# A change to a kernel

A Trainium2 kernel in raw Bass. Each change is traced through the code before it is run; then its result is given, and at the end why.

## The inputs

From the reference program:

~~~python
D_MODEL = 1024
BATCH = 1
SEQ = 256
DEPTH = 2
POOL_WINDOWS = (2, 4, 8, 16)
N_POOL_GROUPS = 4
POOL_GROUP_DIM = 64
POOL_WIDTH = N_POOL_GROUPS * POOL_GROUP_DIM
DIFF_HEADS = 6
DIFF_HEAD_DIM = 64
DIFF_V_DIM = 2 * DIFF_HEAD_DIM
DIFF_QK = 2 * DIFF_HEADS * DIFF_HEAD_DIM
DIFF_WIDTH = DIFF_HEADS * DIFF_V_DIM
DIFF_QBLOCK = 128
CONV_CH = 256
CONV_WIDTH = 31
MOBA_HEADS = 6
MOBA_HEAD_DIM = 128
MOBA_WIDTH = MOBA_HEADS * MOBA_HEAD_DIM
MOBA_BLOCK = 256
MOBA_TOPK = 3
MOBA_QCHUNK = 16
MIX_WIDTH = POOL_WIDTH + DIFF_WIDTH
AB_IN = POOL_WIDTH + 2 * DIFF_QK + DIFF_WIDTH
CD_IN = 2 * CONV_CH + 3 * MOBA_WIDTH
D_FF = -(-8 * D_MODEL // (3 * 256)) * 256
N_AB = (DEPTH + 1) // 2
N_CD = DEPTH // 2
EPS = 1e-6
NEG = -1e30
kernel_name = "hybrid_pool_diffattn_conformer_moba_trunk"
_drawn_inputs = setup_inputs
def setup_inputs(seed: int = 0) -> dict:
    key = jax.random.key(seed)
    ks = jax.random.split(key, 20)
    f32 = jnp.float32
    def nrm(k, shape, s):
        return jax.random.normal(k, shape, f32) * s
    return {
        "x": nrm(ks[0], (BATCH, SEQ, D_MODEL), 1.0),
        "norm_mix_g": 1.0 + nrm(ks[1], (DEPTH, D_MODEL), 0.02),
        "norm_ffn_g": 1.0 + nrm(ks[2], (DEPTH, D_MODEL), 0.02),
        "norm_final_g": 1.0 + nrm(ks[3], (D_MODEL,), 0.02),
        "ab_w_in": nrm(ks[4], (N_AB, D_MODEL, AB_IN), D_MODEL ** -0.5),
        "ab_w_out": nrm(ks[5], (N_AB, MIX_WIDTH, D_MODEL), MIX_WIDTH ** -0.5),
        "pool_w": nrm(ks[6], (N_AB, N_POOL_GROUPS, POOL_GROUP_DIM, POOL_GROUP_DIM), POOL_GROUP_DIM ** -0.5),
        "pool_scale": 1.0 + nrm(ks[7], (N_AB, POOL_WIDTH), 0.02),
        "diff_lambda": nrm(ks[8], (N_AB, 4, DIFF_HEAD_DIM), 0.1),
        "diff_subln_g": 1.0 + nrm(ks[9], (N_AB, DIFF_V_DIM), 0.02),
        "cd_w_in": nrm(ks[10], (N_CD, D_MODEL, CD_IN), D_MODEL ** -0.5),
        "cd_w_out": nrm(ks[11], (N_CD, MIX_WIDTH, D_MODEL), MIX_WIDTH ** -0.5),
        "conv_w": nrm(ks[12], (N_CD, CONV_WIDTH, CONV_CH), CONV_WIDTH ** -0.5),
        "conv_b": nrm(ks[13], (N_CD, CONV_CH), 0.02),
        "conv_ln_g": 1.0 + nrm(ks[14], (N_CD, CONV_CH), 0.02),
        "conv_ln_b": nrm(ks[15], (N_CD, CONV_CH), 0.02),
        "ffn_w_gate": nrm(ks[16], (DEPTH, D_MODEL, D_FF), D_MODEL ** -0.5),
        "ffn_w_up": nrm(ks[17], (DEPTH, D_MODEL, D_FF), D_MODEL ** -0.5),
        "ffn_w_down": nrm(ks[18], (DEPTH, D_FF, D_MODEL), D_FF ** -0.5),
    }
def setup_inputs(seed=0):
    import zlib
    import numpy as np
    out = dict(_drawn_inputs(seed))
    spreads = {}
    factors = {'norm_ffn_g': 3.253,
     'norm_final_g': 3.013,
     'pool_scale': 7.182,
     'diff_subln_g': 3.933,
     'conv_b': 5.781,
     'conv_ln_g': 8.0,
     'conv_ln_b': 8.0}
    for name, (base, spread) in spreads.items():
        noise = np.random.default_rng([zlib.crc32(name.encode()), seed]).standard_normal(out[name].shape)
        drawn = base * np.exp(spread * noise) if base else spread * noise
        out[name] = __import__('jax').numpy.asarray(drawn.astype(out[name].dtype))
    for name, factor in factors.items():
        out[name] = (out[name] * factor).astype(out[name].dtype)
    return out
~~~

## The kernel

This version passes the check below. Parts that the changes do not touch are left out, as marked.

~~~python
import math
from contextlib import ExitStack
import concourse.bass as bass
from concourse import mybir
F32 = mybir.dt.float32
F32R = mybir.dt.float32r
BF16 = mybir.dt.bfloat16
ALU = mybir.AluOpType
ACT = mybir.ActivationFunctionType
AX_X = mybir.AxisListType.X
P = 128
HALVES = 2
EPS = 1e-6
NEG = -1e30
POOL_WINDOWS = (2, 4, 8, 16)
LAM_INIT = 0.8 - 0.6 * math.exp(-0.3 * 0)
IDENT_MADE = 3
MASK_MADE = IDENT_MADE + 3
CONSTS_MADE = MASK_MADE + 1 + sum(1 + (w - 1) for w in POOL_WINDOWS)
CONV_SWISHED = 5
SLAB = 2048
PARTED = 4
# ... lines 23 to 28 stand in the diff
QK_BANKS = (((0, 1), (4, 5), (4, 5)), ((4, 5),) * 3)
Q_FIRST = (0, 3)
R_BANK = 2
SCORE_BANKS = ((0, 1, 2), (0, 1, 2), (6, 4, 5))
PROB_T_BANKS = ((6, 7), (6, 2), (7, 4))
POOL_BANK = 1
OUT_BANK = (3, 7, 5)
Y_BANK = ((3, 7, 6), (3, 7, 7))
def trunk(nc, x, x_cols, norm_mix_g, norm_ffn_g, norm_final_g, params_in, slabs, out):
    SEQ, D = x.shape
    KC = D // P
# ... lines 40 to 44 left out
    HD = 128
    WIDTH = HEADS * HD
    NCH = DFF // 256
    HALFD = D // 2
    assert SEQ == 2 * P and D == 1024 and DFF % 256 == 0 and POOL == 256 and CONV == 256
# ... lines 50 to 53 left out
    SLABS = ffn0[1] + 3 * NCH
    assert slabs.shape[0] == SLABS and params_in.shape[1] == 4 * P + 2 * (TAPS + 4)
# ... lines 56 to 61 left out
    def down_slab(l, i):
        return ffn0[l] + 3 * i + (4 if in_register(i) or i < NCH - 1 else 2)
    ctx = ExitStack()
    with ctx:
        def sb(name, shape, dt=F32):
            return ctx.enter_context(nc.sbuf_tensor(name, shape, dt))
        def sem(name):
            return ctx.enter_context(nc.semaphore(name))
        raw = sb("raw", [P, RAW_SLOTS, SLAB])
        w_hi = sb("w_hi", [P, SLOTS, SLAB], F32R)
        w_lo = sb("w_lo", [P, SLOTS, SLAB], F32R)
        xT_hi = sb("xT_hi", [P, HALVES, KC, P], F32R)
        xT_lo = sb("xT_lo", [P, HALVES, KC, P], F32R)
        yT_hi = sb("yT_hi", [P, HALVES, KC, P], F32R)
        yT_lo = sb("yT_lo", [P, HALVES, KC, P], F32R)
        h = sb("h", [P, HALVES, D])
        xn = sb("xn", [P, D])
        gain = sb("gain", [P, D])
        v = sb("v", [P, HALVES, WIDTH])
        qk_sb = sb("qk_sb", [P, 2, 2, SEQ])
        work = sb("work", [P, 12, P])
        probT = sb("probT", [P, 2, 3, P])
        o_sb = sb("o_sb", [P, HALVES, 2, P])
        branch = sb("branch", [P, 4, TAPS - 1 + SEQ])
        per_count = sb("per_count", [P, 2, SEQ])
        u_sb = sb("u_sb", [P, HALVES, POOL])
        params = sb("params", [P, params_in.shape[1]])
        chan_half = sb("chan_half", [P, 2, 2])
# ... lines 90 to 96 stand in the diff
        meansq = sb("meansq", [P, 4])
        rstd = sb("rstd", [P, 4])
        rmax = sb("rmax", [P, 8])
        nmax = sb("nmax", [P, 8])
        sums = sb("sums", [P, 8])
        coef = sb("coef", [P, 8])
        rsum = sb("rsum", [P, 8])
        osq = sb("osq", [P, 4])
        lam_t = sb("lam_t", [P, 4])
        stats = sb("stats", [P, HALVES, 6])
        mv = sb("mv", [P, HALVES, 2])
        bank = ctx.enter_context(nc.psum_tensor("bank", [P, 8, 512], F32))
# ... lines 109 to 112 left out
        rb = rows[:, 2, :].rearrange("p (n t) -> p n t", n=HALVES)
# ... lines 114 to 122 left out
        tmp_a = work[:, 4:8, :].rearrange("p (n b) k -> p n (b k)", b=2)
        actT_hi = yT_hi[:, :, 0:4, :]
        actT_lo = yT_lo[:, :, 0:4, :]
        UPAD = 16
        u_in = branch[:, 0:2, 0:UPAD + SEQ]
        u_even = branch[:, 2:4, 0:UPAD + SEQ]
        u_odd = xn[:, 0:2 * (UPAD + SEQ)].rearrange("p (b t) -> p b t", b=2)
# ... lines 130 to 135 stand in the diff
        conv_acc = branch[:, 2:4, 0:SEQ]
        x_loaded = [sem(f"x_loaded{i}") for i in range(HALVES)]
        cols_loaded = [sem(f"cols_loaded{i}") for i in range(4)]
        col0_hi = sem("col0_hi")
        cols_hi = sem("cols_hi")
        cols_lo = sem("cols_lo")
        rows_made = sem("rows_made")
# ... lines 143 to 146 left out
        out_stored = sem("out_stored")
        raw_loaded = [sem(f"raw_loaded{i}") for i in range(RAW_SLOTS)]
        first_loaded = [sem(f"first_loaded{i}") for i in range(FIRST_SLABS * FIRST_PARTS)]
        hi_ready = sem("hi_ready")
        lo_ready = sem("lo_ready")
        slab_used = sem("slab_used")
        part_hi = sem("part_hi")
# ... lines 154 to 159 stand in the diff
        pow_done = sem("pow_done")
        normed = sem("normed")
        gain_used = sem("gain_used")
        last_scaled = sem("last_scaled")
        normed_t = sem("normed_t")
        xt_hi = sem("xt_hi")
        xt_lo = sem("xt_lo")
# ... lines 167 to 201 left out
        dve_chain = sem("dve_chain")
        POWS = ([("norm", 0, 0), ("norm", 0, 1)] + [("head", j, 0) for j in range(3)]
                + [("norm", st, hf) for st in (1, 2) for hf in range(2)]
                + [("ln", 0, 0)] + [("norm", st, hf) for st in (3, 4) for hf in range(2)])
        def pow_no(kind, a, b=0):
            return POWS.index((kind, a, b)) + 1
        def slot(s):
            return s % SLOTS
        def norm_no(st, half=0, b=0):
            return 4 * (st - 1) + 2 * half + b
# ... lines 212 to 215 left out
        def _(sp):
            def into_slot(s):
                if in_register(s) or s >= RAW_SLOTS:
                    sp.wait_ge(lo_ready, s - RAW_SLOTS + 1)
            def load(s, static_slot=None):
                t = s if static_slot is None else static_slot
                into_slot(s)
                for c in (slice(0, SLAB // 2), slice(SLAB // 2, SLAB)):
                    sp.dma_start(raw[:, t % RAW_SLOTS, c], slabs[bass.ds(s, 1), :, c].rearrange("o p n -> p (o n)"))\
                        .then_inc(raw_loaded[t % RAW_SLOTS], 16)
            def load_first(s):
                for p in range(FIRST_PARTS):
                    c = slice(p * 512, (p + 1) * 512)
                    sp.dma_start(raw[:, s, c], slabs[s, :, c]).then_inc(first_loaded[FIRST_PARTS * s + p], 16)
                    if s == 0 and p == 1:
                        sp.dma_start(x_rest[:, 2:4, :], cols_of[:, 2:4, :]).then_inc(cols_loaded[2], 16)
                for c0 in range(FIRST_PARTS * 512, SLAB, 256):
                    sp.dma_start(raw[:, s, c0:c0 + 256], slabs[s, :, c0:c0 + 256]).then_inc(raw_loaded[s], 16)
                if s == 0:
                    sp.dma_start(x_rest[:, 4:KC, :], cols_of[:, 4:KC, :]).then_inc(cols_loaded[3], 16)
            def load_gain(st):
                g = [norm_ffn_g[0:1, :], norm_mix_g[1:2, :], norm_ffn_g[1:2, :], norm_final_g][st - 1]
                if st > 1:
                    sp.wait_ge(normed, norm_no(st))
                sp.dma_start(gain[:, :], g.broadcast_to([P, D])).then_inc(gain_loaded, 16)
            def load_mix_in(l):
                for s in range(mix0[l], out0[l]):
# ... lines 243 to 246 left out
                    if s == NAT[0] + 1:
                        load_x()
                        sp.dma_start(params[:, :], params_in).then_inc(params_loaded, 16)
            def load_ffn(l):
# ... lines 251 to 253 left out
                with sp.Fori(2, NCH) as i:
# ... lines 255 to 257 left out
            def load_x():
                sp.wait_ge(cols_lo, KC)
                for half in range(HALVES):
                    sp.dma_start(h[:, half, :], x[half * P:(half + 1) * P, :]).then_inc(x_loaded[half], 16)
            for l in range(2):
                load_mix_in(l)
                load_gain(2 * l + 1)
                for s in range(out0[l], ffn0[l]):
# ... lines 266 to 276 stand in the diff
            made = [0]
            def step(ins):
                made[0] += 1
                ins.then_inc(consts, 1)
                pool.wait_ge(consts, made[0])
            step(nc.gpsimd.memset(power[:, :], -0.5))
            step(nc.gpsimd.memset(ident[:, :], 0.0))
# ... lines 284 to 292 left out
            for g, w in enumerate(POOL_WINDOWS):
                r = slice(64 * (g % 2), 64 * (g % 2) + 64)
# ... lines 295 to 298 left out
            for n, (kind, a, b) in enumerate(POWS):
                pool.wait_ge(pow_asked, n + 1)
                if kind == "norm":
                    o, i, e = rstd[:, b:b + 1], meansq[:, b:b + 1], power[:, 0:1]
                elif kind == "head":
                    o, i, e = osq[:, :], osq[:, :], power[:, :]
                else:
                    o, i, e = rstd[:, 2:4], meansq[:, 2:4], power[:, 0:2]
                nc.gpsimd.tensor_tensor(o, i, e, ALU.pow).then_inc(pow_done, 1)
        @block.scalar
        def _(act):
            A = nc.scalar.activation
            def split_hi(s, static_slot=None, turn=None):
# ... lines 312 to 314 left out
                if static_slot is not None or s >= SLOTS:
                    act.wait_ge(slab_used, s - SLOTS + 1)
                if static_slot is None and s < PARTED:
                    if s >= FIRST_SLABS:
                        part_his(s)
                    c = slice(FIRST_PARTS * 512 if s < FIRST_SLABS else SLAB // 2, SLAB)
                    A(w_hi[:, s, c], raw[:, s % RAW_SLOTS, c], ACT.Copy).then_inc(hi_ready, 1)
                else:
                    A(w_hi[:, t % SLOTS, :], raw[:, t % RAW_SLOTS, :], ACT.Copy).then_inc(hi_ready, 1)
            def part_his(s, p=0):
                if s < FIRST_SLABS:
                    act.wait_ge(first_loaded[FIRST_PARTS * s + p], 16)
                c = slice(p * 512, (p + 1) * 512) if s < FIRST_SLABS else slice(0, SLAB // 2)
                A(w_hi[:, s, c], raw[:, s % RAW_SLOTS, c], ACT.Copy).then_inc(part_hi, 1)
            def cols_his(*ks):
                for k in ks:
                    act.wait_ge(cols_loaded[min(k, 2 + k // 4)], 16)
                    A(xT_hi[:, :, k, :], x_in[k].rearrange("p (n t) -> p n t", n=HALVES), ACT.Copy,
                      scale=gcol[:, k:k + 1]).then_inc(cols_hi, 1)
            def split_his(*slabs):
                for s in slabs:
                    if s < SLABS:
                        split_hi(s)
            def norm_squares(st, half):
                for b in range(2):
                    if st == 0:
                        if b == 0:
                            act.wait_ge(x_loaded[half], 16)
                    else:
                        act.wait_ge(h_added, 4 * (st - 1) + 2 * half + b + 1)
                    if b == 1 or half == 1 or st > 0:
                        act.wait_ge(squared, 4 * st + 2 * half + b)
                    A(xn[:, b * HALFD:(b + 1) * HALFD], h[:, half, b * HALFD:(b + 1) * HALFD], ACT.Square,
                      accum_out=sumsq[:, 2 * half + b:2 * half + b + 1]).then_inc(squared, 1)
            def norm_hi(st, half, blocks=(0, 1)):
                for b in blocks:
                    act.wait_ge(normed_t, norm_no(st, half, b) + 1)
                    A(xT_hi[:, half, 4 * b:4 * b + 4, :].rearrange("p k t -> p (k t)"), bank[:, 6 + b, :],
                      ACT.Copy).then_inc(xt_hi, 1)
            def q_evac(g, sub=0):
                l, j = divmod(g, 3)
                if g == 0:
                    act.wait_ge(*((q_done, 1) if sub == 0 else (slab_used, mix0[0] + NAT[0] + 2)))
                    A(qT[:, sub, :], bank[:, Q_FIRST[sub], 0:SEQ], ACT.Copy).then_inc((q_half, q_copied)[sub], 1)
                    return
                act.wait_ge(q_done, g + 1)
                last = A(qT.rearrange("p s t -> p (s t)"), bank[:, QK_BANKS[l][j][0], :], ACT.Copy)
                if l == 1:
                    act.wait_ge(slab_used, mix0[l] + NAT[l] + 2 * j + 2)
                    last = A(kT.rearrange("p s t -> p (s t)"), bank[:, 5, :], ACT.Copy)
                last.then_inc(q_copied, 1)
            def exps(l, j):
                g, maps = 3 * l + j, 4 if l == 0 else 2
                scale = [rscale[:, 0:1], rscale[:, 1:2]] if l == 0 else [float(HD) ** -0.5] * 2
                b0, *b1 = SCORE_BANKS[j]
                act.wait_ge(nmax_ready, 2 * g + 1)
                for m in range(maps):
                    last = A(p0[:, m, :], bank[:, b0, m * P:(m + 1) * P], ACT.Exp, bias=nmax[:, m:m + 1],
                             scale=scale[0], accum_out=sums[:, m:m + 1])
# ... lines 374 to 381 left out
            def probT_evac(l, j):
                g = 3 * l + j
                for hd in range(1 + l):
                    act.wait_ge(prob_t, 2 * g + hd + 1)
                    A(probT[:, hd, :, :].rearrange("p b q -> p (b q)"), bank[:, PROB_T_BANKS[j][hd], 0:3 * P],
                      ACT.Copy).then_inc(probT_a, 1)
            def o_squares(j):
                act.wait_ge(o_done, j + 1)
                for i in range(4):
                    last = A(o_sb[:, i // 2, i % 2, :], bank[:, OUT_BANK[j], i * P:(i + 1) * P], ACT.Square,
                             accum_out=osq[:, i:i + 1])
                last.then_inc(o_squared, 1)
            def y_hi_evac(l, j):
                act.wait_ge(y_t, 3 * l + j + 1)
                A(yT_hi[:, :, 2 + 2 * j:4 + 2 * j, :],
                  bank[:, Y_BANK[l][j], :].rearrange("p (h k t) -> p h k t", h=2, k=2), ACT.Copy).then_inc(y_hi, 1)
            def mix0_act():
# ... lines 399 to 402 left out
                for half in range(HALVES):
                    act.wait_ge(pow_done, pow_no("norm", 0, half))
                    act.wait_ge(slab_used, 2)
                    A(v[:, half, 0:512], bank[:, 4 + half, :], ACT.Copy, scale=rstd[:, half:half + 1])\
                        .then_inc(nat_copied, 1)
                for half in range(HALVES):
                    act.wait_ge(slab_used, 4)
                    A(u_sb[:, half, :], bank[:, 6 + half, 0:POOL], ACT.Copy, scale=rstd[:, half:half + 1])
                    A(v[:, half, 512:768], bank[:, 6 + half, 256:512], ACT.Copy, scale=rstd[:, half:half + 1])\
                        .then_inc(nat_copied, 1)
                act.wait_ge(rows_t, 1)
                for i in range(2):
                    last = A(rT[:, i, :], bank[:, R_BANK, 0:SEQ], ACT.Copy)
# ... lines 416 to 420 left out
                A(u_in[:, :, UPAD:], bank[:, 6, :].rearrange("p (c t) -> p c t", c=2), ACT.Copy).then_inc(branch_act, 1)
                q_evac(0, 1)
                act.wait_ge(lam_exp, 1)
                A(lam_t[:, 2:4], lam_t[:, 0:2], ACT.Exp).then_inc(lam_exp, 1)
# ... lines 425 to 437 left out
                for c in range(2):
                    A(yT_hi[:, :, c, :], bank[:, POOL_BANK, c * 256:(c + 1) * 256].rearrange("p (h t) -> p h t", h=2),
                      ACT.Copy, scale=chan[:, c, TAPS + 3:TAPS + 4]).then_inc(branch_act, 1)
# ... lines 441 to 449 left out
            def mix1_act():
                m, o, f = mix0[1], out0[1], ffn0[1]
                def gate_tanh(half):
                    act.wait_ge(*((nat_done, 1) if half == 0 else (slab_used, m + 2)))
                    A(tmp_t[:, half, :], bank[:, 4, 256:512], ACT.Tanh, scale=0.5).then_inc(branch_act, 1)
                def v_evac(half):
                    act.wait_ge(*((nat_done, 2) if half == 0 else (slab_used, m + 4)))
                    A(v[:, half, 0:512], bank[:, 5, :], ACT.Copy).then_inc(nat_copied, 1)
                def last_v_evac(half):
                    act.wait_ge(*((nat_done, 3) if half == 0 else (slab_used, m + 5)))
                    A(v[:, half, 512:768], bank[:, 4 + half, 0:256], ACT.Copy).then_inc(nat_copied, 1)
# ... lines 461 to 470 left out
                A(conv_in[:, :, PAD:PAD + SEQ], bank[:, 6, :].rearrange("p (c t) -> p c t", c=2), ACT.Copy,
                  scale=0.5).then_inc(branch_act, 1)
# ... lines 473 to 492 left out
                y_hi_evac(1, 2)
                act.wait_ge(branch_t, 5)
                for c in range(2):
                    A(conv_in[:, c, 0:SEQ], bank[:, 5, c * 256:(c + 1) * 256], ACT.Tanh,
                      bias=chan_half[:, c, 1:2], scale=chan_half[:, c, 0:1]).then_inc(branch_act, 1)
                act.wait_ge(branch_dve, CONV_SWISHED)
# ... lines 499 to 509 stand in the diff
                    if half == 0:
                        act.wait_ge(up_done, NCH * l + i + 1)
                    else:
                        act.wait_ge(slab_used, up_slab(l, i) + 2)
                    A(tmp_t[:, p, :], bank[:, 4 + p, 0:256], ACT.Tanh, scale=0.5).then_inc(tanh_done, 1)
                def at_hi_evac(n, p, ip, half):
                    act.wait_ge(act_t, U + n + 1)
                    A(actT_hi[:, half, 2 * ip:2 * ip + 2, :].rearrange("p k t -> p (k t)"),
                      bank[:, 6 + p, 0:256], ACT.Copy).then_inc(at_hi, 1)
                f = ffn0[l]
                norm_squares(2 * l + 1, 0)
                norm_hi(2 * l + 1, 0)
                split_his(f + 3)
                norm_squares(2 * l + 1, 1)
# ... lines 524 to 556 left out
                split_his(nxt + 1)
                norm_squares(st, 0)
                split_his(nxt + 2)
                tanh(last, 1, 1)
                if l == 0:
                    norm_hi(st, 0, (0,))
                at_hi_evac(2 * last + 1, 1, last % 2, 1)
# ... lines 564 to 574 stand in the diff
            A(lam_t[:, 0:1], power[:, 0:1], ACT.Copy)
            for s in range(FIRST_SLABS):
                for p in range(FIRST_PARTS):
                    if s or p:
                        cols_his(4 * s + p)
                    part_his(s, p)
                cols_his(4 * s + FIRST_PARTS)
# ... lines 582 to 588 left out
        def _(dve):
            V = nc.vector
            chain = [0]
            def link(ins):
                chain[0] += 1
                ins.then_inc(dve_chain, 1)
                dve.wait_ge(dve_chain, chain[0])
            def split_lo(s, static=None):
# ... lines 597 to 601 left out
                c = slice((FIRST_PARTS * 512 if s < FIRST_SLABS else SLAB // 2) if parted else 0, SLAB)
                V.tensor_tensor(w_lo[:, t % SLOTS, c], raw[:, t % RAW_SLOTS, c],
                                w_hi[:, t % SLOTS, c].bitcast(F32), ALU.subtract).then_inc(lo_ready, 1)
            def part_los(s, p=0):
                dve.wait_ge(part_hi, part_no(s, p))
                c = slice(p * 512, (p + 1) * 512) if s < FIRST_SLABS else slice(0, SLAB // 2)
                V.tensor_tensor(w_lo[:, s, c], raw[:, s % RAW_SLOTS, c], w_hi[:, s, c].bitcast(F32), ALU.subtract)\
                    .then_inc(part_lo, 1)
            def split_los(*slabs):
                for s in slabs:
                    if s < SLABS:
                        split_lo(s)
            def cols_los(*ks):
                for k in ks:
                    if k == 0:
                        dve.wait_ge(cols_loaded[0], 16)
                        V.tensor_scalar(xT_hi[:, :, 0, :], x_in[0].rearrange("p (n t) -> p n t", n=HALVES), gcol[:, 0:1],
                                        None, ALU.mult).then_inc(col0_hi, 1)
# ... lines 620 to 622 left out
                    V.scalar_tensor_tensor(xT_lo[:, :, k, :], x_in[k].rearrange("p (n t) -> p n t", n=HALVES),
                                           gcol[:, k:k + 1], xT_hi[:, :, k, :].bitcast(F32), ALU.mult, ALU.subtract)\
                        .then_inc(cols_lo, 1)
            def norm_rows():
                for half in range(HALVES):
                    n = 2 * half
                    dve.wait_ge(squared, n + 2)
                    link(V.tensor_scalar(meansq[:, half:half + 1], sumsq[:, n:n + 1], D * EPS, None, ALU.add))
                    V.tensor_scalar(meansq[:, half:half + 1], meansq[:, half:half + 1], sumsq[:, n + 1:n + 2],
                                    1.0 / D, ALU.add, ALU.mult).then_inc(pow_asked, 1)
                for half in range(HALVES):
                    dve.wait_ge(pow_done, pow_no("norm", 0, half))
                    last = V.tensor_scalar(rb[:, half, :], ident[:, :], 0.0, rstd[:, half:half + 1], ALU.mult, ALU.add)
                last.then_inc(rows_made, 1)
                link(V.tensor_scalar(rscale[:, :], rstd[:, 0:HALVES], float(64) ** -0.5, None, ALU.mult))
            def norm_add(st, half):
                for b in range(2):
                    if half and b:
                        dve.wait_ge(slab_used, (ffn0[0], mix0[1], ffn0[1], SLABS)[st - 1])
                    else:
                        dve.wait_ge(acc_done, 3 * (st - 1) + 2 * half + b + 1)
                    hp = h[:, half, b * HALFD:(b + 1) * HALFD]
                    V.tensor_tensor(hp, bank[:, 2 * half + b, :], hp, ALU.add).then_inc(h_added, 1)
# ... lines 646 to 653 stand in the diff
                n = 4 * st + 2 * half
                dve.wait_ge(squared, n + 1)
                link(V.tensor_scalar(meansq[:, half:half + 1], sumsq[:, 2 * half:2 * half + 1],
                                     D * EPS, None, ALU.add))
                dve.wait_ge(squared, n + 2)
                V.tensor_scalar(meansq[:, half:half + 1], meansq[:, half:half + 1],
                                sumsq[:, 2 * half + 1:2 * half + 2], 1.0 / D, ALU.add, ALU.mult)\
                    .then_inc(pow_asked, 1)
                dve.wait_ge(pow_done, pow_no("norm", st, half))
                dve.wait_ge(gain_loaded, 16 * st)
                if st == 4:
                    V.tensor_scalar(h[:, half, 0:HALFD], gained[:, 0, :], rstd[:, half:half + 1], None,
                                    ALU.mult).then_inc(normed, 1)
                    return
                for b in range(2):
# ... lines 669 to 674 stand in the diff
                    hi = xT_hi[:, half, 4 * b:4 * b + 4, :].rearrange("p k t -> p (k t)")
                    lo = xT_lo[:, half, 4 * b:4 * b + 4, :].rearrange("p k t -> p (k t)")
                    V.tensor_tensor(lo, bank[:, 6 + b, :], hi.bitcast(F32), ALU.subtract).then_inc(xt_lo, 1)
            def k_evac(g):
                if g == 0:
                    dve.wait_ge(k_done, 1)
                    dve.wait_ge(rows_copied, 1)
                else:
                    dve.wait_ge(slab_used, mix0[0] + NAT[0] + 2 * g + 2)
                V.tensor_tensor(kT.rearrange("p s t -> p (s t)"), bank[:, QK_BANKS[0][g][1], :],
                                rT.rearrange("p s t -> p (s t)"), ALU.mult).then_inc(k_copied, 1)
            def maxima(l, j):
                g, maps = 3 * l + j, 4 if l == 0 else 2
                def negated(c, half):
                    if l == 0:
                        return V.tensor_scalar(nmax[:, c], rmax[:, c], rscale[:, half:half + 1], -1.0, ALU.mult, ALU.mult)
                    return V.tensor_scalar(nmax[:, c], rmax[:, c], -float(HD) ** -0.5, None, ALU.mult)
# ... lines 692 to 695 left out
                negated(slice(0, maps), 0).then_inc(nmax_ready, 1)
# ... lines 697 to 700 left out
                negated(slice(4, 4 + maps), 1).then_inc(nmax_ready, 1)
            def combine(j):
                for q, pq in ((0, p0), (1, p1)):
                    dve.wait_ge(exp_done, 2 * j + q + 1)
                    c = slice(4 * q, 4 * q + 4)
                    link(V.reciprocal(rsum[:, c], sums[:, c]))
                    link(V.tensor_tensor(rsum[:, c], rsum[:, c], coef[:, c], ALU.mult))
                    for hd in range(2):
                        last = V.tensor_scalar(pq[:, 2 * hd, :], pq[:, 2 * hd, :],
                                               rsum[:, 4 * q + 2 * hd:4 * q + 2 * hd + 1], None, ALU.mult)
                    link(last)
                    for hd in range(2):
                        last = V.scalar_tensor_tensor(
                            pq[:, 2 * hd, :], pq[:, 2 * hd + 1, :],
                            rsum[:, 4 * q + 2 * hd + 1:4 * q + 2 * hd + 2], pq[:, 2 * hd, :], ALU.mult, ALU.add)
                last.then_inc(probs_ready, 1)
            def normalize(j):
# ... lines 718 to 720 left out
                for q, pq in ((0, p0), (1, p1)):
                    for hd in range(2):
                        last = V.tensor_scalar(pq[:, hd, :], pq[:, hd, :], rsum[:, 4 * q + hd:4 * q + hd + 1],
                                               None, ALU.mult)
# ... lines 725 to 729 left out
            def o_norm(j):
                dve.wait_ge(o_squared, j + 1)
                V.tensor_scalar(osq[:, :], osq[:, :], 1.0 / HD, EPS, ALU.mult, ALU.add).then_inc(pow_asked, 1)
                dve.wait_ge(pow_done, pow_no("head", j))
                for i in range(4):
                    last = V.scalar_tensor_tensor(o_sb[:, i // 2, i % 2, :], bank[:, OUT_BANK[j], i * P:(i + 1) * P],
                                                  osq[:, i:i + 1], subg[:, :], ALU.mult, ALU.mult)
# ... lines 737 to 742 left out
            def prepare():
                dve.wait_ge(params_loaded, 16)
                prod = lam_in[:, :, :].rearrange("p (a b) n -> p a b n", b=2)
                link(V.tensor_tensor(prod[:, :, 0, :], prod[:, :, 0, :], prod[:, :, 1, :], ALU.mult))
                V.reduce_sum(lam_t[:, 0:2], prod[:, :, 0, :], AX_X).then_inc(lam_exp, 1)
                link(V.memset(coef[:, :], 1.0))
                link(V.tensor_scalar(subg[:, :], subg[:, :], 1.0 - LAM_INIT, None, ALU.mult))
                link(V.tensor_scalar(chan_half[:, :, :], chan[:, :, TAPS + 1:TAPS + 3], 0.5, None, ALU.mult))
            def lambda_coef():
                dve.wait_ge(lam_exp, 2)
                link(V.tensor_scalar(lam_t[:, 0:1], lam_t[:, 3:4], lam_t[:, 2:3], -LAM_INIT,
                                     ALU.subtract, ALU.add))
                odd = coef[:, :].rearrange("p (a b) -> p a b", b=2)[:, :, 1]
                link(V.tensor_scalar(odd, odd, lam_t[:, 0:1], None, ALU.mult))
            def pool_means():
                dve.wait_ge(branch_act, 1)
                link(V.tensor_tensor(u_even[:, :, 1:], u_in[:, :, 1:], u_in[:, :, :-1], ALU.add))
                link(V.tensor_tensor(u_odd[:, :, 3:], u_even[:, :, 3:], u_even[:, :, 1:-2], ALU.add))
                link(V.tensor_tensor(u_even[:, 1, 7:], u_odd[:, 1, 7:], u_odd[:, 1, 3:-4], ALU.add))
                link(V.tensor_tensor(u_odd[64:P, 1, 15:], u_even[64:P, 1, 15:], u_even[64:P, 1, 7:-8], ALU.add))
# ... lines 763 to 806 left out
            def conv(n):
                for _ in range(n):
# ... lines 809 to 817 left out
                    else:
                        dve.wait_ge(conv_step, k - 1)
                        V.scalar_tensor_tensor(conv_acc[:, c, :], src, w, conv_acc[:, c, :],
                                               ALU.mult, ALU.add).then_inc(conv_step, 1)
                    conv_n[0] += 1
            def mix1_dve():
                m, o, f = mix0[1], out0[1], ffn0[1]
                def gated_branch(half):
                    dve.wait_ge(branch_act, 3 + half + 1)
                    V.scalar_tensor_tensor(tmp_a[:, half, :], tmp_t[:, half, :], 1.0, bank[:, 4, 0:256],
                                           ALU.add, ALU.mult).then_inc(branch_dve, 1)
# ... lines 829 to 864 left out
                V.tensor_scalar(meansq[:, 2:4], mv[:, :, 1], EPS, None, ALU.add).then_inc(pow_asked, 1)
                normalize(2)
                dve.wait_ge(pow_done, pow_no("ln", 0))
                for half in range(HALVES):
                    last = V.tensor_scalar(ln[:, half, :], bank[:, 5, half * 256:(half + 1) * 256],
                                           mv[:, half, 0:1], rstd[:, 2 + half:3 + half], ALU.subtract, ALU.mult)
# ... lines 871 to 874 left out
                for c in range(2):
                    last = V.tensor_scalar(conv_acc[:, c, :], bank[:, 5, c * 256:(c + 1) * 256],
                                           chan[:, c, TAPS + 1:TAPS + 2], chan[:, c, TAPS + 2:TAPS + 3],
                                           ALU.mult, ALU.add)
                link(last)
                V.scalar_tensor_tensor(conv_acc[:, :, :], conv_in[:, :, 0:SEQ], 1.0, conv_acc[:, :, :],
                                       ALU.add, ALU.mult).then_inc(branch_dve, 1)
                dve.wait_ge(branch_act, 9)
                dve.wait_ge(branch_dve, CONV_SWISHED)
                for half in range(HALVES):
                    last = V.scalar_tensor_tensor(
                        yT_lo[:, half, 0:2, :], conv_acc[:, :, half * P:(half + 1) * P], 0.5,
                        yT_hi[:, half, 0:2, :].bitcast(F32), ALU.mult, ALU.subtract)
                last.then_inc(branch_lo, 1)
            def ffn_dve(l):
                U = 2 * NCH * l
                def activate(n, p):
                    dve.wait_ge(tanh_done, U + n + 1)
                    V.scalar_tensor_tensor(tmp_a[:, p, :], tmp_t[:, p, :], 1.0, bank[:, 4 + p, 0:256],
                                           ALU.add, ALU.mult).then_inc(gated, 1)
                    dve.wait_ge(gated, U + n + 1)
                    V.scalar_tensor_tensor(tmp_a[:, p, :], tmp_a[:, p, :], 0.5, bank[:, 4 + p, 256:512],
                                           ALU.mult, ALU.mult).then_inc(act_ready, 1)
                def at_lo_evac(n, np_, ip, half):
                    dve.wait_ge(at_hi, U + n + 1)
                    hi = actT_hi[:, half, 2 * ip:2 * ip + 2, :].rearrange("p k t -> p (k t)")
                    lo = actT_lo[:, half, 2 * ip:2 * ip + 2, :].rearrange("p k t -> p (k t)")
                    V.tensor_tensor(lo, bank[:, 6 + np_, 0:256], hi.bitcast(F32), ALU.subtract).then_inc(at_lo, 1)
# ... lines 903 to 905 left out
                norm_add(2 * l + 1, 0)
                norm_scale(2 * l + 1, 0)
# ... lines 908 to 910 left out
                norm_add(2 * l + 1, 1)
                norm_scale(2 * l + 1, 1)
# ... lines 913 to 944 left out
                norm_add(st, 0)
                norm_scale(st, 0)
                split_los(nxt + 1)
                activate(2 * last + 1, 1)
                if l == 0:
                    norm_lo(st, 0, (0,))
                at_lo_evac(2 * last + 1, 1, last % 2, 1)
# ... lines 952 to 959 stand in the diff
                    cols_los(4 * s + p)
                    part_los(s, p)
                cols_los(4 * s + FIRST_PARTS)
                split_los(s)
            split_los(2, 3)
            mix0_dve()
# ... lines 966 to 969 left out
        def _(pe):
# ... lines 971 to 974 left out
            def split_product(o, st_hi, st_lo, mv_hi, mv_lo, first, last):
                T.matmul(o, st_hi, mv_lo, start=first, stop=False)
                T.matmul(o, st_hi, mv_hi, start=False, stop=False)
                return T.matmul(o, st_lo, mv_hi, start=False, stop=last)
            def w_part(s, c0, n):
                return w_hi[:, slot(s), c0:c0 + n], w_lo[:, slot(s), c0:c0 + n]
            def unit(s, static, half, b, width=512, slabs=2, release=False, done=None, st=None,
                     midway=None):
                per = KC // slabs
                for k in range(KC):
                    if k == KC // 2 and midway:
                        midway()
                    if st is not None and k % 4 == 0:
                        pe.wait_ge(xt_lo, norm_no(st, half, k // 4) + 1)
                    if k % per == 0:
                        pe.wait_ge(lo_ready, s + k // per + 1)
                    hi, lo = w_part(static + k // per, (k % per) * width, width)
                    last = split_product(bank[:, b, 0:width], xT_hi[:, half, k, :], xT_lo[:, half, k, :],
                                         hi, lo, k == 0, k == KC - 1)
                    if release and k % per == per - 1:
                        last.then_inc(slab_used, 1)
                if not release:
                    last.then_inc(done, 1)
            def first_unit(s, b0):
# ... lines 999 to 1005 left out
                for k in range(KC):
                    t = s + k // 4
                    w1, w2 = w_part(t, (k % 4) * 512, 512)
# ... lines 1009 to 1011 left out
                    for half in range(HALVES):
# ... lines 1013 to 1015 left out
                    for half in range(HALVES):
                        T.matmul(bank[:, b0 + half, :], xT_lo[:, half, k, :], w1, start=False, stop=False)
                    split_done(part_lo, lo_ready, t, k)
                    for half in range(HALVES):
                        last = T.matmul(bank[:, b0 + half, :], xT_hi[:, half, k, :], w2, start=False, stop=k == KC - 1)
                    if k % 4 == 3:
                        last.then_inc(slab_used, 1)
            def rstd_rows():
                pe.wait_ge(rows_made, 1)
                for half in range(HALVES):
                    last = T.transpose(bank[:, R_BANK, half * P:(half + 1) * P], rb[:, half, :], ident[:, :])
                last.then_inc(rows_t, 1)
            def norm_transposes(st, half, blocks=(0, 1)):
                for b in blocks:
                    pe.wait_ge(normed, norm_no(st, half, b) + 1)
                    if half:
                        pe.wait_ge(xt_lo, norm_no(st, 0, b) + 1)
                    for k in range(4):
                        last = T.transpose(bank[:, 6 + b, k * P:(k + 1) * P], xn[:, (4 * b + k) * P:(4 * b + k + 1) * P],
                                           ident[:, :])
                    last.then_inc(normed_t, 1)
            def qk_chunk(l, j):
# ... lines 1038 to 1040 left out
                for n, sub in enumerate((2, 3, 0, 1) if keys_first else range(4)):
# ... lines 1042 to 1049 left out
                    for k in range(KC):
                        hi, lo = w_part(s + k // 4, (k % 4) * 512 + sub * P, P)
                        last = split_product(bank[:, b, c:c + 256], hi, lo, xT_hi[:, :, k, :], xT_lo[:, :, k, :],
                                             k == 0, k == KC - 1)
                        if n == 3 and k % 4 == 3:
                            last.then_inc(slab_used, 1)
# ... lines 1056 to 1140 left out
            def rows_product(s, static, half, b, act_hi, act_lo, first, last_slab):
                pe.wait_ge(lo_ready, s + 1)
                for k in range(2):
                    hi, lo = w_part(static, k * D + b * HALFD, HALFD)
                    last = split_product(bank[:, 2 * half + b, :], act_hi[:, k, :], act_lo[:, k, :],
                                         hi, lo, first and k == 0, last_slab and k == 1)
                if half and b:
                    last.then_inc(slab_used, 1)
                elif last_slab:
                    last.then_inc(acc_done, 1)
# ... lines 1151 to 1260 left out
            def ffn(l):
# ... lines 1262 to 1275 left out
                def down(i, n, static, half, ip, first=False, final=False, between=None):
                    pe.wait_ge(at_lo, U + n + 1)
                    for b in range(2):
                        rows_product(down_slab(l, i), static, half, b, actT_hi[:, half, 2 * ip:2 * ip + 2, :],
                                     actT_lo[:, half, 2 * ip:2 * ip + 2, :], first, final)
                        if b == 0 and between:
                            between()
# ... lines 1283 to 1285 left out
                pe.wait_ge(xt_lo, norm_no(st) + 3)
# ... lines 1287 to 1291 left out
                down(0, 0, f + 4, 0, 0, first=True)
                down(0, 2, f + 4, 1, 0, first=True)
                def chunk(i, p):
                    su, sd = up_slab(l, 2 + p), down_slab(l, 1 + p)
                    up(i, 0, 2 * i, su)
                    transposes(2 * i - 1, 1)
                    down(i - 1, 2 * i - 2 if in_register(i) else unit_no(i - 1, 0), sd, 0, 1 - p)
                    up(i, 1, 2 * i + 1, su)
                    transposes(2 * i, 0)
                    down(i - 1, 2 * i - 1, sd, 1, 1 - p)
# ... lines 1302 to 1306 left out
                transposes(2 * e - 1, 1)
                down(e - 1, 2 * e - 2, down_slab(l, e - 1), 0, (e - 1) % 2, between=lambda: transposes(2 * e, 0))
                down(e, 2 * e, down_slab(l, e), 0, e % 2, final=True)
                up(e, 1, 2 * e + 1, up_slab(l, e))
                if l == 0:
                    norm_transposes(st + 1, 0, (0,))
                down(e - 1, 2 * e - 1, down_slab(l, e - 1), 1, (e - 1) % 2, between=lambda: transposes(2 * e + 1, 1))
# ... lines 1314 to 1320 stand in the diff
                mix(l)
                ffn(l)
_INS = ["x", "x_cols", "norm_mix_g", "norm_ffn_g", "norm_final_g", "params_in", "slabs"]
def kernel(**inputs):
    import numpy as _np
    import concourse.bacc as _bacc
    from concourse import mybir as _mybir
# ... lines 1328 to 1347 left out
    for l in range(2):
# ... lines 1349 to 1358 left out
        gate, up, down = (a[k][l] for k in ("ffn_w_gate", "ffn_w_up", "ffn_w_down"))
        for i in range(11):
            slabs += [columns(k0, 4, (gate, 256 * i, 256), (up, 256 * i, 256)) for k0 in (0, 4)]
            if i:
                slabs.append(rows(down, 256 * (i - 1)))
        slabs.append(rows(down, 2560))
# ... lines 1365 to 1375 left out
~~~

## The check

Each version is built for the chip and then run in the instruction-level simulator with its race detector on. The run must end, and the outputs must be finite and agree with the reference within bounds. A version can fail by a data race, a semaphore race, a deadlock, NaN or inf, wrong values, a read of memory that it has not written, or a refusal by the build. The simulator fills memory that was never written with NaN and refuses most reads of bytes that still belong to an earlier tile. The race detector takes semaphore waits and drains, with what follows from them, as order. Queue order serves between TensorE's matmuls and transposes, except in the row-tile case below; on another engine it does not order a compute instruction's write after an earlier compute instruction's read, whatever the distance. It also counts as data races, when nothing orders them, two engines on one PSUM bank and 32-partition quadrant, reads included; two matmuls from different row tiles of one tiling mode into one bank and quadrant; and two Pool instructions in which different Q7 cores both read or both write the same 16 partitions, the cores being counted from each operand's start partition. A wait on an engine's compute instruction covers its earlier compute instructions. Most reads of SBUF or PSUM bytes last written under another tensor's name are refused, padding included.

## Change 1, to the kernel above

~~~diff
--- before.py
+++ after.py
@@ -23,6 +23,7 @@
 FIRST_SLABS = 2
 FIRST_PARTS = 3
 RAW_SLOTS = 3
+LAST_CUT = 640
 SLOTS = 6
 LOADS = 2
 OUT_ROWS = ((2, 4, 0, 6), (2, 4, 6, 0))
@@ -90,7 +91,7 @@
         ident = sb("ident", [P, P])
         ident_b = sb("ident_b", [P, P], BF16)
         mask_b = sb("mask_b", [P, 4, P], BF16)
-        sumsq = sb("sumsq", [P, 4])
+        sumsq = sb("sumsq", [P, 5])
         rows = sb("rows", [P, 3, SEQ])
         rscale = sb("rscale", [P, HALVES])
         power = sb("power", [P, 4])
@@ -130,6 +131,7 @@
         dT = u_sb
         qT, kT = qk_sb[:, 0, :, :], qk_sb[:, 1, :, :]
         gained = qk_sb[:, :, :, :].rearrange("p m s t -> p m (s t)")
+        gained_row = qk_sb[:, :, :, :].rearrange("p m s t -> p (m s t)")
         ln = xn[:, 0:HALFD].rearrange("p (n t) -> p n t", n=2)
         PAD = TAPS - 1
         conv_in = branch[:, 0:2, 0:PAD + SEQ]
@@ -154,6 +156,7 @@
         part_lo = sem("part_lo")
         consts = sem("consts")
         acc_done = sem("acc_done")
+        edge_done = sem("edge_done")
         h_added = sem("h_added")
         squared = sem("squared")
         pow_asked = sem("pow_asked")
@@ -266,11 +269,12 @@
                     load(s)
                 load_ffn(l)
                 load_gain(2 * l + 2)
-            for half in range(HALVES):
-                for b in range(2):
-                    c = slice(b * HALFD, (b + 1) * HALFD)
-                    sp.wait_ge((normed, last_scaled)[b], (norm_no(4) + 1 + half, 1 + half)[b])
-                    sp.dma_start(out[half * P:(half + 1) * P, c], h[:, half, c]).then_inc(out_stored, 16)
+            for b in range(2):
+                c = slice(b * HALFD, (b + 1) * HALFD)
+                sp.wait_ge((normed, last_scaled)[b], (norm_no(4) + 1, 1)[b])
+                sp.dma_start(out[0:P, c], h[:, 0, c]).then_inc(out_stored, 16)
+            sp.wait_ge(normed, norm_no(4) + 2)
+            sp.dma_start(out[P:2 * P, 0:LAST_CUT], h[:, 1, 0:LAST_CUT]).then_inc(out_stored, 16)
             sp.wait_ge(out_stored, 16 * 2 * HALVES)
         @block.gpsimd
         def _(pool):
@@ -499,11 +503,16 @@
                 A(yT_hi[:, :, 0:2, :].rearrange("p h c t -> p c h t"),
                   conv_acc.rearrange("p c (h t) -> p c h t", h=2), ACT.Copy, scale=0.5).then_inc(branch_act, 1)
                 split_his(f + 2)
+            def last_squares():
+                for n, c in enumerate((slice(0, HALFD), slice(HALFD, HALFD + 256), slice(HALFD + 256, 2 * HALFD))):
+                    act.wait_ge(h_added, 15 + n)
+                    act.wait_ge(squared, 18 + n)
+                    A(xn[:, c], h[:, 1, c], ACT.Square, accum_out=sumsq[:, 2 + n:3 + n]).then_inc(squared, 1)
             def last_scale(half):
                 act.wait_ge(pow_done, pow_no("norm", 4, half))
                 act.wait_ge(gain_used, 2 * half + 2)
-                A(h[:, half, HALFD:], gained[:, 1, :], ACT.Copy, scale=rstd[:, half:half + 1])\
-                    .then_inc(last_scaled, 1)
+                c = slice((HALFD, LAST_CUT)[half], 2 * HALFD)
+                A(h[:, half, c], gained_row[:, c], ACT.Copy, scale=rstd[:, half:half + 1]).then_inc(last_scaled, 1)
             def ffn_act(l):
                 U = 2 * NCH * l
                 def tanh(i, half, p):
@@ -564,11 +573,14 @@
                 if l == 0:
                     norm_hi(st, 0, (1,))
                 split_his(nxt + 3)
-                if l == 1:
+                if l == 0:
+                    norm_squares(st, 1)
+                else:
                     last_scale(0)
-                norm_squares(st, 1)
-                if l == 1:
+                    last_squares()
                     last_scale(1)
+                    act.wait_ge(last_scaled, 2)
+                    act.dma_start(out[P:2 * P, LAST_CUT:], h[:, 1, LAST_CUT:]).then_inc(out_stored, 16)
             act.dma_start(first_cols, x_cols[:, 0:KC + SEQ]).then_inc(cols_loaded[0], 16)
             act.dma_start(x_rest[:, 1, :], cols_of[:, 1, :]).then_inc(cols_loaded[1], 16)
             act.wait_ge(consts, 1)
@@ -646,8 +658,6 @@
                     if st == 4:
                         dve.wait_ge(gain_loaded, 16 * st)
                         dve.wait_ge(h_added, 4 * (st - 1) + 2 * half + b + 1)
-                        if half:
-                            dve.wait_ge((normed, last_scaled)[b], (norm_no(4) + 1, 1)[b])
                         V.tensor_tensor(gained[:, b, :], hp, gain[:, b * HALFD:(b + 1) * HALFD],
                                         ALU.mult).then_inc(gain_used, 1)
             def norm_scale(st, half):
@@ -669,6 +679,32 @@
                     c = slice(b * HALFD, (b + 1) * HALFD)
                     V.scalar_tensor_tensor(xn[:, c], h[:, half, c], rstd[:, half:half + 1], gain[:, c],
                                            ALU.mult, ALU.mult).then_inc(normed, 1)
+            def last_rows():
+                dve.wait_ge(acc_done, 12)
+                V.tensor_tensor(h[:, 1, 0:HALFD], bank[:, 2, :], h[:, 1, 0:HALFD], ALU.add).then_inc(h_added, 1)
+                dve.wait_ge(h_added, 15)
+                dve.wait_ge(normed, norm_no(4) + 1)
+                V.scalar_tensor_tensor(gained[:, 0, :], h[:, 1, 0:HALFD], float(D) ** 0.5, gain[:, 0:HALFD],
+                                       ALU.mult, ALU.mult).then_inc(gain_used, 1)
+                for n in range(2):
+                    dve.wait_ge(*((edge_done, 1) if n == 0 else (slab_used, SLABS)))
+                    c = slice(HALFD + 256 * n, HALFD + 256 * n + 256)
+                    V.tensor_tensor(h[:, 1, c], bank[:, 3, 256 * n:256 * n + 256], h[:, 1, c], ALU.add).then_inc(h_added, 1)
+                dve.wait_ge(squared, 19)
+                V.tensor_scalar(meansq[:, 1:2], sumsq[:, 2:3], D * EPS, None, ALU.add).then_inc(dve_chain, 1)
+                chain[0] += 1
+                dve.wait_ge(last_scaled, 1)
+                dve.wait_ge(h_added, 17)
+                V.scalar_tensor_tensor(gained[:, 1, :], h[:, 1, HALFD:], float(D) ** 0.5, gain[:, HALFD:],
+                                       ALU.mult, ALU.mult).then_inc(gain_used, 1)
+                dve.wait_ge(squared, 21)
+                dve.wait_ge(dve_chain, chain[0])
+                V.tensor_scalar(meansq[:, 1:2], meansq[:, 1:2], sumsq[:, 3:4], sumsq[:, 4:5], ALU.add, ALU.add)\
+                    .then_inc(pow_asked, 1)
+                dve.wait_ge(pow_done, pow_no("norm", 4, 1))
+                dve.wait_ge(gain_used, 4)
+                V.tensor_scalar(h[:, 1, 0:LAST_CUT], gained_row[:, 0:LAST_CUT], rstd[:, 1:2], None,
+                                ALU.mult).then_inc(normed, 1)
             def norm_lo(st, half, blocks=(0, 1)):
                 for b in blocks:
                     dve.wait_ge(xt_hi, norm_no(st, half, b) + 1)
@@ -952,8 +988,11 @@
                 if l == 0:
                     norm_lo(st, 0, (1,))
                 split_los(nxt + 2)
-                norm_add(st, 1)
-                norm_scale(st, 1)
+                if l == 0:
+                    norm_add(st, 1)
+                    norm_scale(st, 1)
+                else:
+                    last_rows()
                 split_los(nxt + 3)
             for s in range(FIRST_SLABS):
                 for p in range(FIRST_PARTS):
@@ -1314,7 +1353,17 @@
                 pe.wait_ge(at_lo, U + 2 * e + 2)
                 if l == 0:
                     norm_transposes(st + 1, 0, (1,))
-                down(e, 2 * e + 1, down_slab(l, e), 1, e % 2, final=True)
+                if l == 0:
+                    down(e, 2 * e + 1, down_slab(l, e), 1, e % 2, final=True)
+                else:
+                    a_hi, a_lo = (t[:, 1, 2 * (e % 2):2 * (e % 2) + 2, :] for t in (actT_hi, actT_lo))
+                    s = down_slab(l, e)
+                    rows_product(s, s, 1, 0, a_hi, a_lo, False, True)
+                    for c in (0, 256):
+                        for k in range(2):
+                            hi, lo = w_part(s, k * D + HALFD + c, 256)
+                            last = split_product(bank[:, 3, c:c + 256], a_hi[:, k, :], a_lo[:, k, :], hi, lo, False, bool(c) and k == 1)
+                        last.then_inc(slab_used if c else edge_done, 1)
             pe.wait_ge(consts, IDENT_MADE)
             keep_warm(9)
             for l in range(2):
~~~

### Trace

1. The diff, hunk by hunk.
   - `LAST_CUT = 640` is a new constant.
   - `sumsq` grows from 4 to 5 fp32 columns.
   - `gained_row` is a flat view of `qk_sb`, 1024 elements per partition, covering `gained[:, 0]` then `gained[:, 1]`.
   - `edge_done` is a new semaphore.
   - SP stores half 0 in two pieces, then `out[P:2P, 0:640]` after `normed`.
   - ACT gains `last_squares` (three squares into `sumsq` columns 2, 3, 4), and `last_scale` uses `gained_row[:, c]` with c from 512 or 640.
   - The ACT tail for l == 1 runs `last_scale(0)`, `last_squares()`, `last_scale(1)` and a store of columns 640 on.
   - `norm_gain` code (its def line is left out) loses the half-1 wait on `normed`/`last_scaled`.
   - DVE gains `last_rows`, which handles half 1 of stage 4.
   - The DVE tail calls it for l == 1.
   - PE for l == 1 computes bank 2 by `rows_product`, then bank 3 in columns 0:256 and 256:512, incrementing `edge_done` and then `slab_used`.

2. `sumsq` and `squared`. Stage 4 half 0 waits for 16 and 17 and leaves `squared` at 18. `last_squares` waits 18, 19, 20 and leaves 21. Columns are 2, 3, 4, inside the new width of 5. DVE waits for 19 before reading column 2 and for 21 before columns 3 and 4. These counts agree.

3. `h_added`. Three earlier stages give 12, and half 0 of stage 4 gives 14. `last_rows` adds 15 (columns 0:512), 16 (512:768) and 17 (768:1024). ACT waits `15 + n` for exactly those slices. DVE waits for 15 before its own read of `h[:, 1, 0:HALFD]` and for 17 before the read of `h[:, 1, HALFD:]`. Same-engine reads after writes are therefore covered, as the Trainium skill's page "VectorE: DVE Perf Modes" requires a semaphore for them.

4. Does `gained` get overwritten too early once the old wait is removed? `gained[:, 0, :]` is last read by the half 0 scale, which increments `normed` to `norm_no(4) + 1` = 13. `last_rows` waits for 13. `gained[:, 1, :]` is last read by ACT's `last_scale(0)`, and `dve.wait_ge(last_scaled, 1)` precedes its rewrite. The waits moved into `last_rows`, so nothing was lost.

5. `gain_used`. Half 0 leaves 2, then `last_rows` makes 3 and 4. `last_scale(1)` waits for 2*1+2 = 4, and DVE waits for 4 before reading `gained_row[:, 0:640]`, which crosses into `gained[:, 1]`. Both parts are written by then.

6. The value. `meansq[:, 1]` = sum0 + D*EPS + sum1 + sum2, no longer divided by D. With power -0.5 this gives rstd / sqrt(D), and both `gained` writes carry `float(D) ** 0.5`. The product is the old one. The first `tensor_scalar` increments `dve_chain` with a deferred wait for `chain[0]`, which comes before `meansq` is reread.

7. Final writes of `h[:, 1]`. DVE writes 0:640 after `squared` 21 and `gain_used` 4. ACT writes 640:1024 after `pow_done`, which follows `pow_asked` and hence `squared` 21, and after `gain_used` 4. The slices are disjoint. Every earlier reader of them has completed.

8. Stores. SP waits 13 and 1 for half 0, then `norm_no(4) + 2` = 14; `normed` gets exactly one increment from `last_rows`. ACT waits `last_scaled` 2 before its DMA. Four stores give 64, and SP waits 16*2*2 = 64. DMA from ACT is a legal HWDGE use, and the total of 64 requires all four to finish.

9. PE, bank 2. `rows_product(s, s, 1, 0, ..., False, True)` has half 1, b 0, so it increments `acc_done` to 3*4 = 12. `last_rows` waits 12 and reads bank 2. PE's following work goes to bank 3, so bank 2 has no conflict. The weight slab argument `s` passed as static is reduced by `slot(s)`; `w_part` does the same in the new loop. Column offset `k * D + HALFD + c` reaches at most 1024+512+256+256 = 2048, the end of the slab.

10. PE, bank 3. For c = 0, k = 0 and 1, six matmuls accumulate into `bank[:, 3, 0:256]`, and the last one carries `edge_done`. For c = 256, six more write `bank[:, 3, 256:512]`, and the last one carries `slab_used`, reaching `SLABS`. All have start False, so the earlier accumulation's bits stay and no partial sum is cleared.

11. What does DVE do between those two increments? With n = 0 the wait is `dve.wait_ge(edge_done, 1)`. It then runs `V.tensor_tensor(h[:, 1, c], bank[:, 3, 0:256], ...)` on all 128 partitions. PE after `edge_done` has no wait before the six matmuls with c = 256, which write the same bank 3, also on all 128 partitions. Could another wait separate them? PE's printed loop holds only `w_part`, `split_product` and the increment. On the DVE side, the waits before this read are `acc_done` 12, `h_added` 15, `normed` 13 and `edge_done` 1, all of which can be met before the second half of the matmuls. `slab_used` is waited for only at n = 1.

12. Do disjoint columns help? The Trainium skill's PSUM page says that TensorE writing and VectorE reading one bank and 32-partition quadrant collide even at disjoint columns, and that the guard must be by bank and quadrant. A bank of 512 fp32 columns contains both 0:256 and 256:512. The check counts such a pair as a data race. So the read of columns 0:256 is unordered against the matmuls into columns 256:512, in all four quadrants.

13. Can the timing or an earlier stop hide it? DVE may arrive late, but the race detector judges by ordering, and nothing orders these accesses. The n = 1 read waits for `slab_used` at `SLABS` and is safe. No cycle appears: PE waits for nothing in `last_rows`, DVE's waits are met by PE, ACT and Pool in turn, and Pool's pow request count for half 1 remains one. The new operands are one PSUM input per DVE instruction and SBUF elsewhere, both legal.

14. Weighing. Counts, scaling, stores and buffer reuse hold. The fault is the split of bank 3: `edge_done` releases a VectorE read while TensorE goes on writing the other half of the same bank. It is present on every schedule as an unordered pair. The forecast is a data race in the form of a PSUM bank conflict, before any output value is judged.

Verdict before the run: it fails with a data race (chance of passing: 4 in 100).

### Result

The version failed with a data race.

~~~text
PsumBankConflict: PSUM bank conflict (core 0): DVE READ(bank) and the earlier PE WRITE(bank) both use PSUM bank 3, partitions 0-31, and nothing orders them: the earlier instruction is PE instruction #2894 and engine DVE is only synchronized with PE instructions through #2888.
Prior Instruction I-4343 :  PE Matmult out=[dt.float32@bank_set+1792:[[4096, 128], [1, 256]]] in=[dt.float32r@w_hi_set+9984:[[12288, 128], [1, 256]], dt.float32r@yT_lo_set+1152:[[2048, 128], [1, 128]]] start_tensor_calc=False stop_tensor_calc=True tile_size=(128, 128) tile_position=(0, 0)  update:S[slab_used]++1
Current Instruction I-1895 : DVE TensorTensor wait:S[edge_done]>=1 out=[dt.float32@h_set+1536:[[2048, 128], [1, 256]]] in=[dt.float32@bank_set+1536:[[4096, 128], [1, 256]], dt.float32@h_set+1536:[[2048, 128], [1, 256]]] op=AluOpType.add  update:S[h_added]++1
~~~

## Trying a fix

Steps 11 and 12 found it: the read waiting for `edge_done` is ordered only through PE #2888, while #2894, six matmuls later, writes bank 3 at 256:512. The repair must end bank 3's writes before `edge_done` and put the remaining product elsewhere.

~~~diff
--- before.py
+++ after.py
@@ -687,8 +687,10 @@
                 V.scalar_tensor_tensor(gained[:, 0, :], h[:, 1, 0:HALFD], float(D) ** 0.5, gain[:, 0:HALFD],
                                        ALU.mult, ALU.mult).then_inc(gain_used, 1)
-                for n in range(2):
-                    dve.wait_ge(*((edge_done, 1) if n == 0 else (slab_used, SLABS)))
-                    c = slice(HALFD + 256 * n, HALFD + 256 * n + 256)
-                    V.tensor_tensor(h[:, 1, c], bank[:, 3, 256 * n:256 * n + 256], h[:, 1, c], ALU.add).then_inc(h_added, 1)
+                dve.wait_ge(edge_done, 1)
+                V.tensor_tensor(h[:, 1, HALFD:], bank[:, 3, :], h[:, 1, HALFD:], ALU.add).then_inc(h_added, 1)
+                dve.wait_ge(slab_used, SLABS)
+                dve.wait_ge(h_added, 16)
+                c = slice(HALFD + 256, D)
+                V.tensor_tensor(h[:, 1, c], bank[:, 4, 0:256], h[:, 1, c], ALU.add).then_inc(h_added, 1)
                 dve.wait_ge(squared, 19)
                 V.tensor_scalar(meansq[:, 1:2], sumsq[:, 2:3], D * EPS, None, ALU.add).then_inc(dve_chain, 1)
@@ -1360,9 +1362,11 @@
                     s = down_slab(l, e)
                     rows_product(s, s, 1, 0, a_hi, a_lo, False, True)
-                    for c in (0, 256):
-                        for k in range(2):
-                            hi, lo = w_part(s, k * D + HALFD + c, 256)
-                            last = split_product(bank[:, 3, c:c + 256], a_hi[:, k, :], a_lo[:, k, :], hi, lo, False, bool(c) and k == 1)
-                        last.then_inc(slab_used if c else edge_done, 1)
+                    for c, k in ((0, 0), (256, 0), (0, 1), (256, 1)):
+                        apart = bool(c) and k == 1
+                        hi, lo = w_part(s, k * D + HALFD + c, 256)
+                        o = bank[:, 4, 0:256] if apart else bank[:, 3, c:c + 256]
+                        last = split_product(o, a_hi[:, k, :], a_lo[:, k, :], hi, lo, apart, bool(c) or k == 1)
+                        if k == 1:
+                            last.then_inc(slab_used if c else edge_done, 1)
             pe.wait_ge(consts, IDENT_MADE)
             keep_warm(9)
~~~

All bank 3 writes now precede `edge_done`; the last three matmuls start afresh in bank 4, whose earlier readers are covered by PE's wait for `at_lo` at `U + 2 * e + 2`. The wide add leaves `h_added` at 16, and the bank 4 add waits for it and leaves 17, so the other counts stay. Remaining risks are a left-out use of bank 4 and a fault in the tail that the first one hid; both seem small. Chance of passing: 86 in 100.

The patched version stopped with an error in the simulator.

~~~text
RuntimeError: I-4339: start=False matmul into bank outside an open accumulation group in that PSUM bank (none started, already stopped, or the data belongs to another group): missing start=True?
~~~

### A second try, on top of the first

The run stopped before it could test the first diagnosis; the first patch fell short in a stop flag of its own. The message names a `start=False` matmul outside an open accumulation group and suggests that the group had already stopped. The patched order is `(0, 0), (256, 0), (0, 1), (256, 1)` with stop at `bool(c) or k == 1`. Thus the second product, into bank 3 at 256:512, stops its group after six matmuls. The third product then returns to bank 3 at 0:256 with `start=False`, after that stop. The error shows that a stop on half of the columns closes the group for the other half too. A repair must stop bank 3 once, at its last matmul, the one that carries `edge_done`. The bank 4 product starts and stops its own group. Stop at `k == 1` gives both.

~~~diff
--- before.py
+++ after.py
@@ -1366,5 +1366,5 @@
                         hi, lo = w_part(s, k * D + HALFD + c, 256)
                         o = bank[:, 4, 0:256] if apart else bank[:, 3, c:c + 256]
-                        last = split_product(o, a_hi[:, k, :], a_lo[:, k, :], hi, lo, apart, bool(c) or k == 1)
+                        last = split_product(o, a_hi[:, k, :], a_lo[:, k, :], hi, lo, apart, k == 1)
                         if k == 1:
                             last.then_inc(slab_used if c else edge_done, 1)
~~~

The first nine matmuls stay in bank 3's open group, and only the ninth stops it and releases `edge_done`; the last three form a complete group in bank 4. The separate banks still remove the unordered pair. The remaining risks are a rule about reading columns 256:512 after a stop on 0:256, a left-out reader of bank 4, and a fault not yet reached in the tail. That a stop on half of the columns closes the group for the other half too makes the first less likely. Chance of passing: 86 in 100.

The patched version passed the check.

The pass confirms the separate banks and the single stop together and was not on a chip; the first patch's run ended before it could test the separate banks, and neither its DVE hunk nor its PE hunk was run alone. That bank 4's earlier readers are covered by the wait for `at_lo` rests in part on left-out lines, and only the simulator has borne it out. The two patches together cure the fault. Three matmuls, not six, may now overlap the early add. "The repair must end bank 3's writes before `edge_done`" is too strong, and so is "the one that carries `edge_done`": in the first version a wait for `slab_used` at `SLABS` before the early add would also order the pair and leave bank 3's one stop on the matmul that carries `slab_used`. That variant was not run.

## Why change 1 failed

The deciding rule is the one in step 12: two engines may not use one bank and quadrant unordered, even at disjoint columns. In the passing kernel `norm_add` waited on `slab_used` at `SLABS` before reading bank 3.

The second run adds a rule of the simulator, as its message puts it for matmuls like these: a `start=False` matmul needs an open accumulation group in its bank, so in this kernel, where all products cover the same quadrants, a stop may not come between products that still accumulate there.

A chip would be harmed too when the accesses overlap: the Trainium skill's page "PSUM — Partial Sum Buffer" gives `PSUM_COLLISION`, status 1004 and mostly wrong read data. The same page gives the flag for a group's last matmul no observable effect on hardware, so the second patch only satisfies the simulator; the first patch removes the collision that a chip would meet.

The trace in hindsight. The forecast was right. Step 11 decided it, with step 12 supplying the bank-and-quadrant rule.

Step 1 is false where it says "`norm_gain` code (its def line is left out)": the hunk at line 646 directly follows the `h_added` line, so the removed wait stood inside the printed `def norm_add(st, half)`. Step 4's conclusion does not depend on that name.

Recounted and correct: `h_added` 15, 16, 17; `squared` 18 to 21; `acc_done` 12; `normed` 13 and 14; six matmuls per half; 64 for the four stores.

The result bears out step 13: the detector reports the missing order. The patched version passed, so the check found no further fault in the tail; the stop error between the two came from the first patch, not from the change.

To carry over. When a PSUM accumulation is split by columns so that another engine can read the first part early, check that the remaining matmuls go to a different bank or to other 32-partition quadrants, or that the read waits for them, or that they wait for the read.
